# A change to a kernel

A Trainium2 kernel in Tile. Each change is traced through the code before it is run; then its result is given, and at the end why.

## The inputs

From the reference program:

~~~python
D_MODEL = 1024
BATCH = 1
SEQ = 256
DEPTH = 1
CHUNK = 64
N_META = 16
HEAD_DIM = 64
Q_BLOCK = 128
POOL_WINDOWS = (2, 4, 8, 16)
N_POOL_GROUPS = 4
POOL_WIDTH = D_MODEL // 4
POOL_GROUP = POOL_WIDTH // N_POOL_GROUPS
FOX_HEADS = (3 * D_MODEL // 8) // HEAD_DIM
FOX_WIDTH = FOX_HEADS * HEAD_DIM
SB_HEADS = (3 * D_MODEL // 8) // HEAD_DIM
SB_WIDTH = SB_HEADS * HEAD_DIM
MIX_WIDTH = POOL_WIDTH + FOX_WIDTH + SB_WIDTH
IN_WIDTH = POOL_WIDTH + 3 * FOX_WIDTH + FOX_HEADS + 3 * SB_WIDTH
IN_SPLITS = (
    POOL_WIDTH,
    POOL_WIDTH + FOX_WIDTH,
    POOL_WIDTH + 2 * FOX_WIDTH,
    POOL_WIDTH + 3 * FOX_WIDTH,
    POOL_WIDTH + 3 * FOX_WIDTH + FOX_HEADS,
    POOL_WIDTH + 3 * FOX_WIDTH + FOX_HEADS + SB_WIDTH,
    POOL_WIDTH + 3 * FOX_WIDTH + FOX_HEADS + 2 * SB_WIDTH,
)
D_FF = ((8 * D_MODEL // 3 + 255) // 256) * 256
EPS = 1e-6
MIX_WIDTH_2 = D_MODEL
CONV_WIDTH = MIX_WIDTH_2 // 2
CONV_GROUPS = 8
CONV_K = 3
MLSTM_HEADS = 4
CHUNK_2 = 128
def setup_inputs(seed=0):
    out = dict(first_inputs(seed))
    for name, value in second_inputs(seed + 1).items():
        if name != "x":
            out[name + "_2"] = value
    return out
def setup_inputs(seed=0):
    import zlib
    import numpy as np
    out = dict(_drawn_inputs(seed))
    spreads = {}
    factors = {'conv_b_2': 5.061, 'gate_i_bias_2': 8.0, 'mlstm_norm_2': 3.255, 'norm_ffn2_post_2': 3.669}
    for name, (base, spread) in spreads.items():
        noise = np.random.default_rng([zlib.crc32(name.encode()), seed]).standard_normal(out[name].shape)
        drawn = base * np.exp(spread * noise) if base else spread * noise
        out[name] = __import__('jax').numpy.asarray(drawn.astype(out[name].dtype))
    for name, factor in factors.items():
        out[name] = (out[name] * factor).astype(out[name].dtype)
    return out
~~~

## The kernel

This version passes the check below. Parts that the changes do not touch are left out, as marked.

~~~python
from contextlib import ExitStack
import numpy as np
import concourse.bass as bass
import concourse.tile as tile
from concourse import mybir
from concourse._compat import with_exitstack
F32 = mybir.dt.float32
F32R = mybir.dt.float32r
AF = mybir.ActivationFunctionType
ALU = mybir.AluOpType
AX = mybir.AxisListType
PSUM = bass.MemoryType.PSUM
D = 1024
NM = 16
S = 256
T = NM + S
FF = 2816
# ... lines 18 to 20 left out
_C = {}
def _consts():
    p = np.arange(128)[:, None]
    cols = []
    def add(name, a):
        full = np.zeros((128, a.shape[1]), np.float32)
        full[: a.shape[0]] = a
        at = sum(c.shape[1] for c in cols)
        _C[name] = (at, a.shape[1])
        cols.append(full)
# ... lines 31 to 55 left out
    add("nsel2", sel)
    j = np.arange(-128, 256)[None, :]
    add("le", (j <= p))
    x = np.arange(128)[None, :]
    z = np.zeros((128, 128))
    add("mge", np.concatenate([z + NEG, np.where(x >= p, 0.0, NEG), z], 1))
    add("mle", np.concatenate([z, np.where(x <= p, 0.0, NEG), z + NEG], 1))
# ... lines 63 to 68 stand in the diff
        self.extra, self.turn = None, 0
    def put(self, name, ap):
        if name in self.dbg:
            self.nc.sync.dma_start(self.dbg[name], ap)
    def bank(self, name):
        return self.ps.tile([128, 512], F32, tag="b", name=name)
    def c(self, name, rows=128, lo=0, n=None):
        at, w = _C[name]
# ... lines 77 to 86 stand in the diff
        else:
            self.nc.vector.scalar_tensor_tensor(out, src, scale, hi.bitcast(F32), op0=ALU.mult, op1=ALU.subtract)
    def mm3(self, out, l, r, start, stop, skip=False):
        (lh, ll), (rh, rl) = l, r
        mm = self.nc.tensor.matmul
        mm(out, lh, rh, start=start, stop=False, skip_group_check=skip)
        mm(out, lh, rl, start=False, stop=False, skip_group_check=skip)
        mm(out, ll, rh, start=False, stop=stop, skip_group_check=skip)
    def unit(self, srcs, K, C, later=None):
        per = min(K, 1024 // C)
        subs = []
        for k0 in range(0, K, per):
            n = per * C
            raw = self.wraw.tile([128, 1024], F32, tag="raw", name="raw")
            rv = raw[:, :n].rearrange("p (k c) -> p k c", k=per)
            for c0, c1, src in srcs:
                self.nc.sync.dma_start(rv[:, :, c0:c1], src[:, k0 : k0 + per, :])
            sub = self.wsub
            if self.extra is not None:
                self.turn = (self.turn + 1) % 16
# ... lines 107 to 113 stand in the diff
                later.append(split)
            subs.append((h, l))
        def get(k):
            h, l = subs[k // per]
            o = (k % per) * C
            return h[:, o : o + C], l[:, o : o + C]
        return get
    def narrow(self, pool, src, C):
        raw = pool.tile([128, 8, C], F32, name="nraw")
        self.nc.sync.dma_start(raw, src)
        h = pool.tile([128, 8, C], F32R, name="nh")
        l = pool.tile([128, 8, C], F32R, name="nl")
        self.hi(h, raw)
        self.lo(l, raw, h)
        return lambda k: (h[:, k, :], l[:, k, :])
    def rows(self, w, k0, K, c0, C):
        return w[k0 * 128 : (k0 + K) * 128, c0 : c0 + C].rearrange("(k p) c -> p k c", p=128)
    def gain(self, v):
        t = self.gpool.tile([128, D], F32, tag="gain", name="gain")
        self.nc.gpsimd.dma_start(t, v.to_broadcast([128, D]))
        return t
    def rstd(self, ss, n=1):
        nc = self.nc
        ms = self.small.tile([128, n], F32, tag=f"ms{n}", name="ms")
        nc.vector.tensor_scalar(ms, ss, 1.0 / D, EPS, op0=ALU.mult, op1=ALU.add)
        r = self.small.tile([128, n], F32, tag=f"rs{n}", name="rs")
        nc.gpsimd.tensor_tensor(r, ms, self.mhalf[:, 0:1], op=ALU.pow)
# ... lines 141 to 147 stand in the diff
        if len(parts) == 2:
            self.nc.vector.tensor_tensor(ss[:, 0:1], ss[:, 0:1], ss[:, 1:2], op=ALU.add)
        return ss[:, 0:1]
    def to_T(self, src, at, n=128):
        nc = self.nc
        per = 8 if n < 64 else 4
        for k0 in range(0, 8, per):
            tp = self.bank("tp").rearrange("p (k n) -> p k n", k=per)[:, :, :n]
            for k in range(per):
                nc.tensor.transpose(tp[:, k, :], src[:n, (k0 + k) * 128 : (k0 + k + 1) * 128], self.c("ident", n, 0, n))
            dst = self.xh[:, k0 : k0 + per, at : at + n]
            self.hi(dst, tp)
            self.lo(self.xl[:, k0 : k0 + per, at : at + n], tp, dst)
    def x(self, k, half):
        o = NM + 128 * half
        return self.xh[:, k, o : o + 128], self.xl[:, k, o : o + 128]
    def setup(self):
        nc, tc, ctx = self.nc, self.tc, self.ctx
        pool = lambda name, bufs, **k: ctx.enter_context(tc.tile_pool(name=name, bufs=bufs, **k))
        self.ps = pool("ps", 8, space=PSUM)
        self.cp = pool("cp", 1)
        self.small = pool("small", 4)
        self.gpool = pool("gp", 2)
        self.wraw = pool("wraw", 4)
        self.wsub = pool("wsub", 6)
        self.res = pool("res", 1)
        self.xh = self.cp.tile([128, 8, T], F32R, name="xh")
        self.xl = self.cp.tile([128, 8, T], F32R, name="xl")
        self.work = pool("work", 2)
        self.const = self.cp.tile([128, _RAT], F32, name="const")
        self.mhalf = self.cp.tile([128, 1], F32, name="mhalf")
        nc.vector.memset(self.mhalf, -0.5)
        nc.scalar.preload_act_table_set("natural_log_exp_and_others")
        self.epst = self.cp.tile([128, 1], F32, name="epst")
        nc.vector.memset(self.epst, EPS)
        self.onet = self.cp.tile([128, 1], F32, name="onet")
        nc.vector.memset(self.onet, 1.0)
# ... lines 185 to 197 stand in the diff
        for v in ("pool_scale", "fox_out_gain", "sb_out_gain", "conv_b_2", "conv_w_2"):
            src = r128(a[v]) if v != "conv_w_2" else a[v].rearrange("o j (t p) -> (o j t) p", p=128)
            n = src.shape[0]
            nc.sync.dma_start(vr[at : at + n, :], src)
            setattr(self, "at_" + v, at)
            at += n
        tp = self.bank("tpv")
        nc.tensor.transpose(tp[:, :24], vr, self.c("ident", 24, 0, 24))
        self.vec = self.cp.tile([128, 24], F32, name="vec")
# ... lines 207 to 210 left out
    def logsig(self, pool, z, shape, tag):
        nc = self.nc
        t = pool.tile(shape, F32, tag=tag, name=tag + "t")
        nc.scalar.activation(t, z, AF.Abs)
        nc.scalar.activation(t, t, AF.Exp, scale=-1.0)
        nc.scalar.activation(t, t, AF.Ln, bias=self.onet[: shape[0]])
# ... lines 217 to 223 stand in the diff
            pool = lambda name, bufs=1: mix.enter_context(tc.tile_pool(name=name, bufs=bufs))
            bp = pool("b1")
            bw = pool("b1w", 2)
            mm = lambda *a_, **k_: nc.tensor.matmul(*a_, skip_group_check=True, **k_)
            meta = self.gpool.tile([128, D], F32, tag="gain", name="meta")[:NM]
            g1 = self.gpool.tile([128, D], F32, tag="gain", name="gain")
            nc.sync.dma_start(xs[0], a["x"][0:128, :])
            nc.scalar.dma_start(meta, a["meta_tokens"])
            nc.sync.dma_start(g1, a["norm1"].to_broadcast([128, D]))
            nc.scalar.dma_start(self.const[:, :128], a["const"][:, :128])
            nc.sync.dma_start(xs[1], a["x"][128:256, :])
            win = a["w_in"]
            splits = []
            wpool = self.unit([(0, 256, self.rows(win, 0, 8, 0, 256))], 8, 256, splits)
            with tc.manual_schedule(engines={mybir.EngineType.Activation, mybir.EngineType.DVE}):
# ... lines 239 to 266 stand in the diff
                for k in range(8):
                    wh, wl = get(k)
                    self.mm3(ps[:m, : T - n0], (wh[:, c0 : c0 + m], wl[:, c0 : c0 + m]),
                             (xh[:, k, n0:], xl[:, k, n0:]), k == 0, k == 7)
                return ps[:m, : T - n0]
            def wu(c0, C):
                return self.unit([(0, C, self.rows(win, 0, 8, c0, C))], 8, C)
            def split2(name, ps, m, n, scale=1.0, bufs=1):
                h = bp.tile([m, n], F32R, tag=name + "h", name=name + "h", bufs=bufs)
                l = bp.tile([m, n], F32R, tag=name + "l", name=name + "l", bufs=bufs)
                self.hi(h, ps, scale)
                self.lo(l, ps, h, None if scale == 1.0 else scale)
                return h, l
            yh = bp.tile([128, 8, S], F32R, name="y1h")
            yl = bp.tile([128, 8, S], F32R, name="y1l")
            def qkv(c0):
                for i in range(5):
                    C = 256 if i < 4 else 128
                    get = wu(c0 + 256 * i, C)
                    for j in range(C // 128):
                        t = 2 * i + j
                        ps = proj(get, 128 * j, 128, NM if t < 3 else 0)
# ... lines 289 to 292 left out
                        else:
                            v = bp.tile([128, T], F32, tag="vT", name="vT", bufs=4)
# ... lines 295 to 297 left out
            for t in range(2):
                for p in range(2):
                    pair = []
                    for x in "hl":
                        v = bp.tile([128, 192], F32R, name=f"vp{x}{t}{p}")
                        nc.gpsimd.memset(v.bitcast(F32), 0.0)
                        pair.append(v)
                    vpad[t, p] = pair
            def zeroed(nm):
                pair = []
                for x in "hl":
                    t = bp.tile([128, 512], F32R, name=nm + x)
                    nc.gpsimd.memset(t[:, 0:128].bitcast(F32), 0.0)
                    pair.append(t)
# ... lines 312 to 314 left out
            def vpads(vT, nm, p, joint):
                tiles = []
                tp = self.bank("tpv")
                for t in range(2):
                    nc.tensor.transpose(tp[:, 128 * t : 128 * t + 128], vT[:, NM + 128 * t : NM + 128 * (t + 1)], self.c("ident"))
# ... lines 320 to 323 left out
                nc.gpsimd.tensor_copy(vm[0:64, o : o + 16], vT[0:64, 0:NM])
                nc.gpsimd.tensor_copy(vm[64:128, o + 16 : o + 32], vT[64:128, 0:NM])
                nc.tensor.transpose(tp[:w, 256:384], vm, self.c("ident"))
                for t in range(2):
                    vh, vl = vpad[t, p % 2]
                    src = tp[:, 128 * t : 128 * t + 128].rearrange("p (i c) -> p i c", i=2)
                    dst = lambda x: x.rearrange("p (i c) -> p i c", c=64)[:, 0::2, :]
                    self.hi(dst(vh), src)
                    self.lo(dst(vl), src, dst(vh))
                    tiles.append((vh, vl))
                return tiles, split2(f"vmT{p}", tp[:w, 256:384], w, 128)
            def av(o, i, vt, pth, ptl, first):
                for t in (1, 0):
                    vh, vl = vt[t]
                    sl = slice(0, 256) if t else slice(256, 512)
                    self.mm3(o, (vh[:, 64 * i : 64 * i + 128], vl[:, 64 * i : 64 * i + 128]),
                             (pth[:, sl], ptl[:, sl]), first and t == 1, False, True)
            def headnorm1(o):
                sq = bw.tile([128, S], F32, tag="sq", name="sq")
                nc.scalar.activation(sq, o, AF.Square)
                return sq
            def headnorm2(o, sq, gain, k):
# ... lines 346 to 349 left out
                nc.scalar.activation(r, r, AF.Exp, scale=-0.5)
                y = bw.tile([128, S], F32, tag="sq", name="y")
                nc.vector.scalar_tensor_tensor(y, o, gain, r, op0=ALU.mult, op1=ALU.mult)
                self.hi(yh[:, k, :], y)
                self.lo(yl[:, k, :], y, yh[:, k, :])
            pw = bp.tile([128, 2, 128], F32, name="pw")
# ... lines 356 to 360 left out
            def pool_u(t):
# ... lines 362 to 366 left out
                for step in range(2 + 2 * t):
# ... lines 368 to 372 left out
                    if step >= 2 * t:
                        q = slice(0, 64) if step == 2 * t else slice(64, 128)
                        nc.vector.scalar_tensor_tensor(d[q], cur[q, NM:], 1.0 / w, u[q, NM:], op0=ALU.mult, op1=ALU.subtract)
                U[t] = d
            def pool_w(t):
                ps = self.bank("pl")
                nc.tensor.matmul(ps[:, :S], pw[:, t, :], U[t], start=True, stop=True)
                sc = self.col("pool_scale", t)
                nc.scalar.activation(yh[:, t, :], ps[:, :S], AF.Copy, scale=sc)
# ... lines 382 to 388 stand in the diff
            z = bw.tile([6, T], F32, tag="hr", name="flz")
            nc.vector.tensor_scalar(z, fl, fb, None, op0=ALU.add)
            lf = self.logsig(bw, z, [6, T], "P21")
            fox, sb = [], []
            ftiles = qkv(256)
            fox.append(next(ftiles))
            self.constants()
            pool_weights()
            for _ in range(2):
                fox.append(next(ftiles))
            lts = []
            lt = bp.tile([128, 3, 2, 128], F32R, tag="ltkm", name="lt")
            nc.gpsimd.memset(lt.bitcast(F32), 0.0)
            for i, (t0, n) in enumerate(((0, NM), (NM, 128), (NM + 128, 128))):
# ... lines 403 to 405 left out
                src = tp[:n, None, :6].to_broadcast([n, 4, 6])
                self.hi(pair[0][:n, :, 0:6], src)
                self.lo(pair[1][:n, :, 0:6], src, pair[0][:n, :, 0:6])
                lts.append((pair, n, t0))
            for _ in range(2):
                fox.append(next(ftiles))
# ... lines 412 to 416 left out
            C = bp.tile([102, T], F32R, name="C")
            self.hi(C, cps[:102, :T])
            for j in (32, 96):
                self.lo(C[j : j + 6], cps[j : j + 6, :T], C[j : j + 6])
# ... lines 421 to 424 left out
            def f_scores(h):
# ... lines 426 to 432 left out
                sl = slice(64 * i, 64 * i + 64)
                for half in range(2):
# ... lines 435 to 437 left out
                    self.mm3(sp[:, :T], (qh[sl, qs], ql[sl, qs]), (kh[sl], kl[sl]), True, False)
# ... lines 439 to 442 left out
                    nc.vector.tensor_tensor_reduce(s_[:, :w], sp[:, :w], self.c("causal", 128, T - w, w), 1.0, -3e38,
                                                   op0=ALU.add, op1=ALU.max, accum_out=mx)
                    nc.vector.tensor_scalar(mx, mx, -1.0, None, op0=ALU.mult)
                    sm = self.small.tile([128, 1], F32, tag="sm", name="sm")
                    nc.scalar.activation(s_[:, :w], s_[:, :w], AF.Exp, bias=mx, accum_out=sm)
                    nc.vector.reciprocal(sm, sm)
                    nc.vector.tensor_scalar(P2[half][:, i, :], s_[:, NM:w], sm, None, op0=ALU.mult)
                    nc.vector.tensor_scalar(PM[half][:, i, :], s_[:, :NM], sm, None, op0=ALU.mult)
            def f_transpose(h):
# ... lines 452 to 458 left out
                self.hi(pth[:, 128:512], tp[:, :384])
                self.lo(ptl[:, 128:512], tp[:, :384], pth[:, 128:512])
                if i:
# ... lines 462 to 464 left out
                    pmh = bw.tile([32, S], F32R, tag="pmh", name="pmh", bufs=1)
                    pml = bw.tile([32, S], F32R, tag="pml", name="pml", bufs=1)
                    self.hi(pmh, tp[:32, :S])
                    self.lo(pml, tp[:32, :S], pmh)
# ... lines 469 to 482 left out
            T_ = lambda: sb.append(next(stiles))
# ... lines 484 to 514 left out
            km2 = bp.tile([128, 2, 3, 96], F32R, tag="ltkm", name="km")
            nc.gpsimd.memset(km2.bitcast(F32), 0.0)
            for x in range(2):
                km = km2[:, x]
                for p in range(3):
                    for i in range(2):
                        sl = slice(64 * i, 64 * i + 64)
                        at = 16 * (2 * p + i)
                        nc.gpsimd.tensor_copy(km[sl, p, at : at + 16], sb[3 + p][x][sl, 0:NM].bitcast(F32))
                kms.append(km)
            G = {}
            def softplus(z, m, n, tag):
                t = bw.tile([m, n], F32, tag=tag, name="spl")
                nc.scalar.activation(t, z, AF.Abs)
                nc.scalar.activation(t, t, AF.Exp, scale=-1.0)
# ... lines 530 to 532 left out
            def s_meta():
# ... lines 534 to 537 left out
                h_ = bp.tile([96, S], F32R, tag="sMh", name="sMh")
                l_ = bp.tile([96, S], F32R, tag="sMl", name="sMl")
                self.hi(h_, s_)
                self.lo(l_, s_, h_)
# ... lines 542 to 545 left out
            def s_scores(h):
                p, i = divmod(h, 2)
                (qh, ql), (kh, kl) = sb[p], sb[3 + p]
                sl = slice(64 * i, 64 * i + 64)
                z = self.bank("sz")
                for t in (1, 0):
                    zz = z[:, 0:256] if t else z[:, 256:512]
                    ks = slice(NM + 128 * t, NM + 128 * t + 128)
                    self.mm3(zz, (kh[sl, ks], kl[sl, ks]), (qh[sl], ql[sl]), t == 1, False, True)
# ... lines 555 to 561 left out
                self.lo(sl_[:, 128:512], s_, sh[:, 128:512])
            def s_later(h):
# ... lines 564 to 576 left out
                self.lo(al[:, 128:512], e, ah[:, 128:512])
# ... lines 578 to 582 left out
            def s_metaexp():
                e = bw.tile([96, S], F32, tag="hr", name="eM")
                nc.scalar.activation(e, G["zM"], AF.Exp)
                h_ = bp.tile([96, S], F32R, tag="sMh", name="eMh")
                l_ = bp.tile([96, S], F32R, tag="sMl", name="eMl")
                self.hi(h_, e)
                self.lo(l_, e, h_)
# ... lines 590 to 612 left out
            for p in range(3):
                s_norm(p)
            self.put("yh", yh.bitcast(F32))
            self.put("yl", yl.bitcast(F32))
            acc = self.outproj(a["w_out"], yh, yl, range(8))
            for half in range(2):
# ... lines 619 to 625 stand in the diff
        def part(half, i):
            if not 0 <= i < 8:
                return
            k = order[i]
            if half == 0:
                got[i] = self.unit([(0, D, self.rows(w, k, 1, 0, D))], 1, D)
            wh, wl = got[i](0)
            hs = slice(128 * half, 128 * half + 128)
            for n in range(2):
                sl = slice(512 * n, 512 * n + 512)
                self.mm3(acc[half][n], (yh[:, k, hs], yl[:, k, hs]), (wh[:, sl], wl[:, sl]), i == 0, i == 7)
        for i in range(8 + LAG):
# ... lines 638 to 644 stand in the diff
        if True:
            gus, dns, ps, gs, gT, acc, rstd = {}, {}, {}, {}, {}, [None, None], [None, None]
            def load_gu(c):
                if c < NCH:
                    gus[c] = self.unit([(0, 256, self.rows(wg, 0, 8, 256 * c, 256)),
                                        (256, 512, self.rows(wu, 0, 8, up0 + 256 * c, 256))], 8, 512)
            def load_dn(c):
                if 0 <= c < NCH:
                    dns[c] = self.unit([(0, D, self.rows(wd, 2 * c, 2, 0, D))], 2, D)
            def gate_up(half, c, part):
                if not 0 <= c < NCH:
                    return
                if part == 0:
                    ps[half] = self.bank("gu")
                b = ps[half]
                for k in range(4 * part, 4 * part + 4):
                    self.mm3(b, self.x(k, half), gus[c](k), k == 0, k == 7)
                if part == 0:
                    return
                sg = fp.tile([128, 256], F32, tag="sg", name="sg")
                nc.scalar.activation(sg, b[:, 0:256], AF.Silu, scale=rstd[half])
                g = fp.tile([128, 256], F32, tag="g", name="g")
                nc.vector.scalar_tensor_tensor(g, b[:, 256:512], rstd[half], sg, op0=ALU.mult, op1=ALU.mult)
                gs[half] = g
            def transpose(half, c):
                if not 0 <= c < NCH:
                    return
                tp = self.bank("gtp")
                for j in range(2):
                    nc.tensor.transpose(tp[:, 128 * j : 128 * j + 128], gs[half][:, 128 * j : 128 * j + 128], self.c("ident"))
                gh = fp.tile([128, 256], F32R, tag="gh", name="gh")
                gl = fp.tile([128, 256], F32R, tag="gl", name="gl")
                self.hi(gh, tp[:, :256])
                self.lo(gl, tp[:, :256], gh)
                gT[half] = gh, gl
            def down(half, c):
                if not 0 <= c < NCH:
                    return
                if c == 0:
                    acc[half] = [self.bank("acc") for _ in range(2)]
                gh, gl = gT[half]
                for j in range(2):
                    wh, wl = dns[c](j)
                    js = slice(128 * j, 128 * j + 128)
                    for n in range(2):
                        sl = slice(512 * n, 512 * n + 512)
# ... lines 691 to 733 stand in the diff
        if scale != 1.0:
            nc.vector.tensor_scalar(r, r, scale, None, op0=ALU.mult)
        t = self.work.tile([128, D], F32, tag="xn", name="pt")
        for n in range(2):
# ... lines 738 to 744 stand in the diff
        with mix:
# ... lines 746 to 752 stand in the diff
            nc.gpsimd.dma_start(gb[:, 8:16], a["gate_f_bias_2"].to_broadcast([128, 8]))
            hg = bp.tile([128, 512], F32, name="hg")
            nc.gpsimd.dma_start(hg, a["mlstm_norm_2"].to_broadcast([128, 512]))
            z = bp.tile([128, 2, 16], F32, name="gz")
            sgo = [bp.tile([128, 512], F32, name=f"sgo{h}") for h in range(2)]
            vx = [bp.tile([128, 4, 129], F32, name=f"vx{h}") for h in range(2)]
            def tokmajor(ps, get, C, half, ks=range(8)):
                for k in ks:
                    self.mm3(ps[:, :C], self.x(k, half), get(k), k == 0, k == 7)
            def gates(half):
                ps = self.bank("tg")
                tokmajor(ps, gg, 16, half)
                nc.vector.tensor_tensor(z[:, half, :], ps[:, :16], gb, op=ALU.add)
            def values(half):
                ps = self.bank("tv")
                tokmajor(ps, gv, 512, half)
                nc.gpsimd.memset(vx[half][:, :, 128:129], 1.0)
                nc.scalar.copy(vx[half][:, :, 0:128], ps.rearrange("p (h c) -> p h c", h=4))
            def outgate(half, ps):
                nc.scalar.activation(sgo[half], ps, AF.Sigmoid)
# ... lines 773 to 791 stand in the diff
                for k in range(8):
                    wh, wl = get(k)
                    self.mm3(ps[:, :S], (wh[:, c0 : c0 + 128], wl[:, c0 : c0 + 128]),
                             (self.xh[:, k, NM:], self.xl[:, k, NM:]), k == 0, k == 7)
                return ps[:, :S]
            lf = self.logsig(bw, z[:, :, 8:16], [128, 2, 8], "lf")
            lw = [bp.tile([128, 2, 2, 36], F32R, name=f"lw{i}") for i in range(2)]
            liw = bp.tile([128, 2, 36], F32, name="liw")
# ... lines 800 to 802 left out
            for d in range(2):
                cs = slice(32 * d, 32 * d + 4)
                src = lf[:, :, 4 * d : 4 * d + 4]
                self.hi(lw[0][:, :, d, cs], src)
                self.lo(lw[1][:, :, d, cs], src, lw[0][:, :, d, cs])
                nc.vector.tensor_copy(liw[:, :, cs], z[:, :, 4 * d : 4 * d + 4])
            qk = []
            R = bp.tile([128, S], F32, name="R")
            MU = bp.tile([128, S], F32R, name="MU")
            rt = bp.tile([128, 2, 100], F32, name="rt")
            def qk_tiles(u):
                get = self.unit([(0, 256, self.rows(w, 0, 8, 1536 + 256 * u, 256))], 8, 256)
                for j in range(2):
                    ps = featmajor(get, 128 * j)
                    h = bp.tile([128, S], F32R, name=f"qk{u}{j}h")
                    l = bp.tile([128, S], F32R, name=f"qk{u}{j}l")
                    self.hi(h, ps, 1.0 if u else 0.125)
                    self.lo(l, ps, h, None if u else 0.125)
                    qk.append((h, l))
            def gate_rows():
# ... lines 823 to 833 left out
                bT = bp.tile([36, S], F32, name="bT")
# ... lines 835 to 837 left out
                mus = [bp.tile([36, S], F32, name=f"mu{i}") for i in range(2)]
# ... lines 839 to 851 left out
                nc.scalar.activation(R[64:100], R[64:100], AF.Exp, scale=-1.0)
                nc.gpsimd.memset(MU.bitcast(F32), 0.0)
                self.hi(MU[0:36], mu)
                self.lo(MU[64:100], mu, MU[0:36])
# ... lines 856 to 860 left out
            hsum = [bp.tile([128, 4, 128], F32, name=f"hs{i}") for i in range(2)]
            M = {}
            def m_scores(h):
                p, sl = h // 2, slice(64 * (h % 2), 64 * (h % 2) + 64)
                (qh, ql), (kh, kl) = qk[p], qk[2 + p]
                sc = self.bank("sc")
                for c in range(2):
                    ks = slice(128 * c, 128 * c + 128)
                    self.mm3(sc[:, 256 * c : 256 * c + 256], (kh[sl, ks], kl[sl, ks]), (qh[sl], ql[sl]), c == 0, c == 1)
                ss = bw.tile([128, 512], F32, tag="ss", name="ssc")
                nc.scalar.copy(ss, sc)
                for d in range(2):
                    e = self.bank("pe")
                    for c in range(2):
                        ec = e[:, 256 * c : 256 * c + 256]
                        mm(ec, self.c("nsel2", 100, 4 * d + h, 1).to_broadcast([100, 128]), MU[0:100], start=c == 0, stop=False)
# ... lines 877 to 879 left out
                    for c in range(2):
# ... lines 881 to 886 left out
                        nc.vector.tensor_tensor(pt_[:, r0:r1], pt_[:, r0:r1], ss[:, r0:r1], op=ALU.mult)
                    M[h, d] = pt_
            def m_av(h):
                for c in range(2):
# ... lines 891 to 905 left out
                    nc.scalar.activation(hf, nd[:, 0:128], AF.Copy, scale=dn[:, 0:1])
                    nc.vector.scalar_tensor_tensor(hsum[c][:, h, :], nd[:, 256:384], dn[:, 1:2], hf, op0=ALU.mult, op1=ALU.add)
            yh = bp.tile([128, 8, S], F32R, name="y2h")
            yl = bp.tile([128, 8, S], F32R, name="y2l")
            Y = {}
            def m_norm():
                for c in range(2):
                    s4 = self.small.tile([128, 4], F32, tag="s4", name="s4")
                    for h in range(4):
                        nc.scalar.activation(bw.tile([128, 128], F32, tag="hf", name="junk"), hsum[c][:, h, :], AF.Square, accum_out=s4[:, h : h + 1])
                    nc.vector.tensor_scalar(s4, s4, 1.0 / 128, EPS, op0=ALU.mult, op1=ALU.add)
# ... lines 917 to 919 left out
                    for h in range(4):
                        hs_ = slice(128 * h, 128 * h + 128)
                        nc.vector.scalar_tensor_tensor(ym[:, hs_], hsum[c][:, h, :], r4[:, h : h + 1], sgo[c][:, hs_], op0=ALU.mult, op1=ALU.mult)
                    Y[c] = ym
            def m_out():
                for c in range(2):
# ... lines 926 to 929 left out
                    self.hi(yh[:, 4:8, dst], tp)
                    self.lo(yl[:, 4:8, dst], tp, yh[:, 4:8, dst])
            def conv():
                for u in range(2):
                    cs, ys = [], []
                    for part, c0 in enumerate((512, 1024, 0)):
                        get = self.unit([(0, 256, self.rows(w, 0, 8, c0 + 256 * u, 256))], 8, 256)
                        for j in range(2):
                            t = 2 * u + j
                            ps = featmajor(get, 128 * j)
                            if part == 0:
                                c = bw.tile([128, S], F32, tag=f"cg{j}", name="cg")
                                nc.scalar.copy(c, ps)
                                cs.append(c)
                            elif part == 1:
                                up = bw.tile([128, S + 2], F32, tag="cu", name="cu")
                                nc.gpsimd.memset(up[:, 0:1], 0.0)
                                nc.gpsimd.memset(up[:, S + 1 : S + 2], 0.0)
                                nc.vector.tensor_tensor(up[:, 1 : S + 1], ps, cs[j], op=ALU.mult)
                                y = bw.tile([128, S], F32, tag=f"cy{j}", name="cy")
                                nc.vector.tensor_scalar(y, up[:, 0:S], self.col("conv_w_2", t), self.col("conv_b_2", t), op0=ALU.mult, op1=ALU.add)
                                for x in (1, 2):
                                    nc.vector.scalar_tensor_tensor(y, up[:, x : x + S], self.col("conv_w_2", 4 * x + t), y, op0=ALU.mult, op1=ALU.add)
                                ys.append(y)
                            else:
                                y = ys[j]
                                nc.vector.tensor_tensor(y, y, ps, op=ALU.mult)
                                self.hi(yh[:, t, :], y)
                                self.lo(yl[:, t, :], y, yh[:, t, :])
# ... lines 959 to 963 left out
            for _ in range(3):
# ... lines 965 to 981 left out
            for _ in cv:
                pass
            m_out()
            self.put("y2h", yh.bitcast(F32))
            self.put("y2l", yl.bitcast(F32))
            acc = self.outproj(a["w_mix_out_2"], yh, yl, (4, 5, 6, 7, 0, 1, 2, 3))
# ... lines 988 to 993 stand in the diff
        xs = []
# ... lines 995 to 1043 stand in the diff
        Kern(ctx, tc, a, out, dbg).run()
_INS = [
    "x", "meta_tokens", "norm1", "w_in", "forget_bias", "pool_w", "pool_scale", "fox_out_gain", "sb_out_gain",
    "w_out", "norm2", "w_gate", "w_up", "w_down", "final_norm", "norm_ffn1_pre_2", "norm_ffn1_post_2",
    "w_ffn1_in_2", "w_ffn1_out_2", "norm_mix_pre_2", "norm_mix_post_2", "w_mix_in_2", "conv_w_2", "conv_b_2",
    "gate_i_bias_2", "gate_f_bias_2", "mlstm_norm_2", "w_mix_out_2", "norm_ffn2_pre_2", "norm_ffn2_post_2",
    "w_ffn2_in_2", "w_ffn2_out_2",
]
_KEEP = ("conv_w_2", "norm1")
def _aps(nc, inputs):
    arrays, args = {}, {}
    for name in _INS + ["const"]:
        v = _CONST if name == "const" else np.ascontiguousarray(inputs[name])
        arrays[f"in_{name}_dram"] = v
        ap = nc.dram_tensor(f"in_{name}_dram", v.shape, mybir.dt.from_np(v.dtype), kind="ExternalInput").ap()
        if name == "final_norm":
            ap = ap.rearrange("(o n) -> o n", o=1)
        elif len(v.shape) >= 3 and name != "conv_w_2":
# ... lines 1062 to 1064 left out
def kernel(**inputs):
# ... lines 1066 to 1069 left out
    out = nc.dram_tensor("out_0_dram", (1, S, D), F32, kind="ExternalOutput").ap()
# ... lines 1071 to 1074 left out
~~~

## The check

Each version is built for the chip and then run in the instruction-level simulator with its race detector on. The run must end, and the outputs must be finite and agree with the reference within bounds. A version can fail by a data race, a semaphore race, a deadlock, NaN or inf, wrong values, a read of memory that it has not written, or a refusal by the build. The simulator fills memory that was never written with NaN and refuses most reads of bytes that still belong to an earlier tile. Tile gives a tile its slot at its first write; tiles of one tag take their slots in the order in which the code first writes them, while other ready work may be reordered; a deadlock over slots is found when the kernel is built.

## Change 1, to the kernel above

~~~diff
--- before.py
+++ after.py
@@ -63,6 +63,7 @@
     return np.concatenate(cols, 1).astype(np.float32)
 _CONST = _consts()
 _RAT = _C["identr"][0]
+_MAT = _C["nsel2"][0]
 class Kern:
     def __init__(self, ctx, tc, a, out, dbg=None, stop=None):
         self.ctx, self.tc, self.nc, self.a, self.out, self.dbg = ctx, tc, tc.nc, a, out, dbg or {}
@@ -77,10 +78,18 @@
         n = w if n is None else n
         if at < _RAT:
             return self.const[:rows, at + lo : at + lo + n]
-        at -= _RAT
-        return self.constr[:rows, at + lo : at + lo + n]
+        t, at = (self.constr, at - _RAT) if at < _MAT else (self.constm, at - _MAT)
+        return t[:rows, at + lo : at + lo + n]
+    def constants_r(self, pool, name, c0, c1):
+        t = pool.tile([128, c1 - c0], F32R, name=name)
+        for i in range(c0, c1, 1024):
+            w = min(1024, c1 - i)
+            tmp = self.wraw.tile([128, 1024], F32, tag="raw", name="ctmp")
+            self.nc.sync.dma_start(tmp[:, :w], self.a["const"][:, i : i + w])
+            self.nc.vector.tensor_copy(t[:, i - c0 : i - c0 + w], tmp[:, :w])
+        return t
     def hi(self, out, src, scale=1.0):
-        self.nc.scalar.activation(out, src, AF.Copy, scale=scale)
+        return self.nc.scalar.activation(out, src, AF.Copy, scale=scale)
     def lo(self, out, src, hi, scale=None):
         if scale is None:
             self.nc.vector.tensor_tensor(out, src, hi.bitcast(F32), op=ALU.subtract)
@@ -107,7 +116,7 @@
                 sub = self.wsub if self.turn in (0, 3, 6, 8, 11, 13) else self.extra
             h = sub.tile([128, 1024], F32R, tag="wh", name="wh")
             l = sub.tile([128, 1024], F32R, tag="wl", name="wl")
-            split = lambda h=h[:, :n], l=l[:, :n], raw=raw[:, :n]: (self.hi(h, raw), self.lo(l, raw, h))
+            split = lambda h=h[:, :n], l=l[:, :n], raw=raw[:, :n]: (self.hi(h, raw), self.lo(l, raw, h))[0]
             if later is None:
                 split()
             else:
@@ -141,7 +150,7 @@
         return r
     def sumsq(self, parts):
         ss = self.small.tile([128, 2], F32, tag="ss", name="ss")
-        junk = self.work.tile([128, D], F32, tag="xn", name="junk")
+        junk = self.work.tile([128, D], mybir.dt.bfloat16, tag="junk", name="junk", bufs=1)
         for i, src in enumerate(parts):
             w = src.shape[1]
             self.nc.scalar.activation(junk[:, w * i : w * i + w], src, AF.Square, accum_out=ss[:, i : i + 1])
@@ -185,13 +194,7 @@
     def constants(self):
         nc, a = self.nc, self.a
         nc.sync.dma_start(self.const[:, 128:], a["const"][:, 128:_RAT])
-        c1 = _CONST.shape[1]
-        self.constr = self.cp.tile([128, c1 - _RAT], F32R, name="constr")
-        for i in range(_RAT, c1, 1024):
-            w = min(1024, c1 - i)
-            tmp = self.wraw.tile([128, 1024], F32, tag="raw", name="ctmp")
-            nc.sync.dma_start(tmp[:, :w], a["const"][:, i : i + w])
-            nc.vector.tensor_copy(self.constr[:, i - _RAT : i - _RAT + w], tmp[:, :w])
+        self.constr = self.constants_r(self.cp, "constr", _RAT, _MAT)
         vr = self.cp.tile([24, 128], F32, name="vr")
         r128 = lambda v: v.rearrange("o (t p) -> (o t) p", p=128)
         at = 0
@@ -217,7 +220,7 @@
         r = pool.tile(shape, F32, tag=tag, name=tag + "r")
         nc.vector.scalar_tensor_tensor(r, z, 0.0, t, op0=ALU.min, op1=ALU.subtract)
         return r
-    def block1_mix(self, xs):
+    def block1_mix(self, xs, done):
         nc, tc, a = self.nc, self.tc, self.a
         mix = ExitStack()
         with mix:
@@ -239,28 +242,30 @@
                 todo = {}
                 def stats(i, src, n):
                     ss = self.small.tile([128, 1], F32, tag="ss1", name="ss")
-                    xn = self.work.tile([128, D], F32, tag="xn", name="xn1")
-                    nc.scalar.activation(xn[:n], src, AF.Square, accum_out=ss[:n])
+                    junk = self.wraw.tile([128, D], F32, tag="raw", name="junk")
+                    nc.scalar.activation(junk[:n], src, AF.Square, accum_out=ss[:n])
                     nc.vector.tensor_scalar(ss[:n], ss[:n], 1.0 / D, EPS, op0=ALU.mult, op1=ALU.add)
                     r = self.small.tile([128, 1], F32, tag="rs1", name="rs")
                     nc.gpsimd.tensor_tensor(r[:n], ss[:n], self.mhalf[:n], op=ALU.pow)
-                    todo[i] = src, n, r, xn
+                    todo[i] = src, n, r
                 def scaled(i):
-                    src, n, r, xn = todo[i]
+                    src, n, r = todo[i]
+                    xn = self.work.tile([128, D], F32, tag="xn", name="xn1")
                     for j in range(2):
                         sl = slice(512 * j, 512 * j + 512)
                         nc.vector.scalar_tensor_tensor(xn[:n, sl], src[:, sl], r[:n], g1[:n, sl], op0=ALU.mult, op1=ALU.mult)
+                    return xn
                 stats(0, xs[0], 128)
                 stats(2, meta, NM)
-                scaled(0)
-                scaled(2)
-                self.to_T(todo[0][3], NM)
-                self.to_T(todo[2][3], 0, NM)
+                x0 = scaled(0)
+                xm = scaled(2)
                 stats(1, xs[1], 128)
-                scaled(1)
+                self.to_T(x0, NM)
+                self.to_T(xm, 0, NM)
+                x1 = scaled(1)
                 splits[0]()
-                self.to_T(todo[1][3], NM + 128)
-                splits[1]()
+                self.to_T(x1, NM + 128)
+                tail = splits[1]()
             xh, xl = self.xh, self.xl
             def proj(get, c0, m, n0):
                 ps = self.bank("pj")
@@ -382,7 +387,8 @@
                 nc.vector.scalar_tensor_tensor(yl[:, t, :], ps[:, :S], sc, yh[:, t, :].bitcast(F32), op0=ALU.mult, op1=ALU.subtract)
             pool_u(0)
             pool_u(1)
-            gl = self.narrow(bp, self.rows(win, 0, 8, 1408, 6), 6)
+            with tc.issue_after(tail.ins):
+                gl = self.narrow(bp, self.rows(win, 0, 8, 1408, 6), 6)
             fl = proj(gl, 0, 6, 0)
             fb = bp.tile([6, 1], F32, name="fb")
             nc.sync.dma_start(fb, a["forget_bias"].rearrange("o h -> h o"))
@@ -619,7 +625,7 @@
                 for n in range(2):
                     sl = slice(512 * n, 512 * n + 512)
                     nc.vector.tensor_tensor(xs[half][:, sl], xs[half][:, sl], acc[half][n], op=ALU.add)
-        return xs
+                done(half)
     def outproj(self, w, yh, yl, order):
         acc = [[self.bank("acc") for _ in range(2)] for _ in range(2)]
         got = {}
@@ -638,7 +644,7 @@
             part(0, i)
             part(1, i - LAG)
         return acc
-    def ffn(self, pre, wg, wu, wd, up0, done):
+    def ffn(self, xn, wg, wu, wd, up0, done):
         nc, tc = self.nc, self.tc
         NCH = FF // 256
         fp = self.fp
@@ -691,43 +697,53 @@
                         self.mm3(acc[half][n], (gh[:, js], gl[:, js]), (wh[:, sl], wl[:, sl]), c == 0 and j == 0, c == NCH - 1 and j == 1)
                 if c == NCH - 1:
                     done(half, acc[half])
-            rstd[0] = pre(0)
-            for c in range(NCH + 1):
+            def pre(half):
+                t, rstd[half] = xn[half]
+                self.to_T(t, NM + 128 * half)
+            pre(0)
+            L = NCH - 1
+            for c in range(NCH):
                 load_gu(c)
                 gate_up(0, c, 0)
                 load_dn(c - 1)
-                if c < NCH:
-                    transpose(0, c - 1)
-                    gate_up(0, c, 1)
-                    down(0, c - 1)
-                else:
-                    transpose(0, c - 1)
+                transpose(0, c - 1)
+                gate_up(0, c, 1)
+                down(0, c - 1)
                 if c == 1:
-                    rstd[1] = pre(1)
-                gate_up(1, c - 1, 0)
-                if c == NCH:
-                    down(0, c - 1)
-                transpose(1, c - 2)
-                gate_up(1, c - 1, 1)
-                down(1, c - 2)
-            transpose(1, NCH - 1)
-            down(1, NCH - 1)
-    def gained(self, h, g, half):
+                    pre(1)
+                if c < L:
+                    gate_up(1, c - 1, 0)
+                    transpose(1, c - 2)
+                    gate_up(1, c - 1, 1)
+                    down(1, c - 2)
+            load_dn(L)
+            gate_up(1, L - 1, 0)
+            transpose(1, L - 2)
+            transpose(0, L)
+            gate_up(1, L - 1, 1)
+            down(1, L - 2)
+            down(0, L)
+            gate_up(1, L, 0)
+            transpose(1, L - 1)
+            gate_up(1, L, 1)
+            down(1, L - 1)
+            transpose(1, L)
+            down(1, L)
+    def gained(self, h, g):
         nc = self.nc
         xn = self.work.tile([128, D], F32, tag="xn", name="xn")
         for j in range(2):
             sl = slice(512 * j, 512 * j + 512)
             nc.vector.tensor_tensor(xn[:, sl], h[:, sl], g[:, sl], op=ALU.mult)
-        self.to_T(xn, NM + 128 * half)
-        return self.rstd(self.sumsq([h]))
-    def normed(self, h, g, half):
+        return xn, self.rstd(self.sumsq([h]))
+    def normed(self, h, g):
         nc = self.nc
         r = self.rstd(self.sumsq([h]))
         xn = self.work.tile([128, D], F32, tag="xn", name="xn")
         for j in range(2):
             sl = slice(512 * j, 512 * j + 512)
             nc.vector.scalar_tensor_tensor(xn[:, sl], h[:, sl], r, g[:, sl], op0=ALU.mult, op1=ALU.mult)
-        self.to_T(xn, NM + 128 * half)
+        return xn
     def post(self, x, banks, g, scale):
         nc = self.nc
         r = self.rstd(self.sumsq(banks))
@@ -738,7 +754,7 @@
             sl = slice(512 * n, 512 * n + 512)
             nc.vector.scalar_tensor_tensor(t[:, sl], banks[n], r, g[:, sl], op0=ALU.mult, op1=ALU.mult)
             nc.vector.tensor_tensor(x[:, sl], x[:, sl], t[:, sl], op=ALU.add)
-    def mixer2(self, xs):
+    def mixer2(self, xs, xn, done):
         nc, tc, a = self.nc, self.tc, self.a
         mix = ExitStack()
         mm = nc.tensor.matmul
@@ -746,7 +762,6 @@
             pool = lambda name, bufs=1: mix.enter_context(tc.tile_pool(name=name, bufs=bufs))
             bp = pool("b2")
             bw = pool("b2w", 2)
-            gm = self.gain(a["norm_mix_pre_2"])
             w = a["w_mix_in_2"]
             gb = bp.tile([128, 16], F32, name="gb")
             nc.gpsimd.dma_start(gb[:, 0:8], a["gate_i_bias_2"].to_broadcast([128, 8]))
@@ -773,19 +788,20 @@
                 nc.gpsimd.tensor_tensor(sgo[half], sgo[half], hg, op=ALU.mult)
             gg = self.narrow(bp, self.rows(w, 0, 8, 3072, 16), 16)
             gv = self.unit([(0, 512, self.rows(w, 0, 8, 2048, 512))], 8, 512)
-            self.normed(xs[0], gm, 0)
+            self.to_T(xn[0], NM)
             values(0)
-            self.normed(xs[1], gm, 1)
+            self.constm = self.constants_r(bp, "constm", _MAT, _CONST.shape[1])
             go = self.unit([(0, 512, self.rows(w, 0, 8, 2560, 512))], 8, 512)
             po = [self.bank("to") for _ in range(2)]
             tokmajor(po[0], go, 512, 0, range(4))
+            gates(0)
+            self.to_T(xn[1], NM + 128)
             values(1)
             tokmajor(po[0], go, 512, 0, range(4, 8))
             outgate(0, po[0])
             tokmajor(po[1], go, 512, 1)
             outgate(1, po[1])
             tc.keep_in_program_order(nc.scalar.preload_act_table_set("natural_log_exp_and_others"))
-            gates(0)
             gates(1)
             def featmajor(get, c0):
                 ps = self.bank("fm")
@@ -988,6 +1004,7 @@
             g = self.gain(a["norm_mix_post_2"])
             for half in range(2):
                 self.post(xs[half], acc[half], g, 1.0)
+                done(half)
     def run(self):
         nc, a, tc = self.nc, self.a, self.tc
         self.setup()
@@ -995,49 +1012,52 @@
         for half in range(2):
             x = self.res.tile([128, D], F32, name=f"x{half}")
             xs.append(x)
-        self.block1_mix(xs)
-        for half in range(2):
-            self.put(f"h1_{half}", xs[half])
-        g2 = self.gain(a["norm2"])
-        gf = []
+        xn, gain = {}, {}
         ffn = ExitStack()
+        def named(name):
+            if name not in gain:
+                gain[name] = self.gain(a[name])
+            return gain[name]
         def open_ffn():
             self.fp = ffn.enter_context(tc.tile_pool(name="ffn", bufs=2))
             self.extra = ffn.enter_context(tc.tile_pool(name="wsub2", bufs=9))
         def close_ffn():
             self.extra = None
             ffn.close()
-        open_ffn()
-        def done(half, banks):
+        def after_mix1(half):
+            self.put(f"h1_{half}", xs[half])
+            xn[half] = self.gained(xs[half], named("norm2"))
+        def after_ffn(half, banks):
             x = xs[half]
-            if not gf:
-                gf.append(self.gain(a["final_norm"]))
             for n in range(2):
                 sl = slice(512 * n, 512 * n + 512)
                 nc.vector.tensor_tensor(x[:, sl], x[:, sl], banks[n], op=ALU.add)
             r = self.rstd(self.sumsq([x]))
             for n in range(2):
                 sl = slice(512 * n, 512 * n + 512)
-                nc.vector.scalar_tensor_tensor(x[:, sl], x[:, sl], r, gf[0][:, sl], op0=ALU.mult, op1=ALU.mult)
+                nc.vector.scalar_tensor_tensor(x[:, sl], x[:, sl], r, named("final_norm")[:, sl], op0=ALU.mult, op1=ALU.mult)
             self.put(f"h2_{half}", x)
-        self.ffn(lambda half: self.gained(xs[half], g2, half), a["w_gate"], a["w_up"], a["w_down"], 0, done)
-        for n in (1, 2):
-            g = self.gain(a[f"norm_ffn{n}_pre_2"])
-            gp = []
-            def done(half, banks):
-                if not gp:
-                    gp.append(self.gain(a[f"norm_ffn{n}_post_2"]))
-                self.post(xs[half], banks, gp[0], 0.5)
-                self.put(f"h{2 * n + 1}_{half}", xs[half])
-                if n == 2:
-                    nc.sync.dma_start(self.out[128 * half : 128 * half + 128, :], xs[half])
-            self.ffn(lambda half: self.gained(xs[half], g, half), a[f"w_ffn{n}_in_2"], a[f"w_ffn{n}_in_2"], a[f"w_ffn{n}_out_2"], FF, done)
-            close_ffn()
-            if n == 1:
-                self.mixer2(xs)
-                open_ffn()
-                for half in range(2):
-                    self.put(f"h4_{half}", xs[half])
+            xn[half] = self.gained(x, named("norm_ffn1_pre_2"))
+        def after_ffn1(half, banks):
+            self.post(xs[half], banks, named("norm_ffn1_post_2"), 0.5)
+            self.put(f"h3_{half}", xs[half])
+            xn[half] = self.normed(xs[half], named("norm_mix_pre_2"))
+        def after_mix2(half):
+            self.put(f"h4_{half}", xs[half])
+            xn[half] = self.gained(xs[half], named("norm_ffn2_pre_2"))
+        def after_ffn2(half, banks):
+            self.post(xs[half], banks, named("norm_ffn2_post_2"), 0.5)
+            self.put(f"h5_{half}", xs[half])
+            nc.sync.dma_start(self.out[128 * half : 128 * half + 128, :], xs[half])
+        self.block1_mix(xs, after_mix1)
+        open_ffn()
+        self.ffn(xn, a["w_gate"], a["w_up"], a["w_down"], 0, after_ffn)
+        self.ffn(xn, a["w_ffn1_in_2"], a["w_ffn1_in_2"], a["w_ffn1_out_2"], FF, after_ffn1)
+        close_ffn()
+        self.mixer2(xs, xn, after_mix2)
+        open_ffn()
+        self.ffn(xn, a["w_ffn2_in_2"], a["w_ffn2_in_2"], a["w_ffn2_out_2"], FF, after_ffn2)
+        close_ffn()
 @with_exitstack
 def tile_two_blocks(ctx: ExitStack, tc: tile.TileContext, a, out, dbg=None):
     with tc.manual_schedule(engines={mybir.EngineType.PE}):
~~~

### Trace

1. The hunks, in order.
- `_MAT` marks the column where `nsel2` starts.
- `c()` sends columns at or above `_MAT` to a new tile `constm`; `constants_r` is the old copy loop (tag `raw`).
- `hi` and `split` return the ScalarE instruction.
- `sumsq` junk becomes bf16, tag `junk`, bufs=1, pool `work`: 2 KiB more per partition.
- `constr` shrinks to `_RAT:_MAT`.
- Block 1 head: junk moves to tag `raw` (4 slots); `xn` is created in `scaled`; `stats(1)` moves up.
- `narrow` goes under `issue_after(tail.ins)`.
- `done(half)` is called after each residual add.
- `ffn`: `pre` only transposes; the tail is rewritten.
- `gained` and `normed` return `xn` without transposing.
- `mixer2`: `constm` in `b2`, `gates(0)` earlier, `done(half)`.
- `run`: callbacks, cached gains (tag `gain`, 2 slots); `xn` (tag `xn`, 2 slots) now lives across phases.

2. Constants. `nsel2`, `le`, `mge`, `mle` are the printed names from `_MAT` on; `le` is 384 wide, the masks 384 each. The printed reader `self.c("nsel2", 100, ...)` sits in `m_scores`, after `self.constm = ...`, which writes every column through `tensor_copy`. The readers of `le`, `mge`, `mle` are left out. The copy into F32R is the old instruction with a new destination, SBUF to SBUF on VectorE.

3. `sumsq` junk. ScalarE writes bf16 into SBUF, columns 0:512 and 512:1024 for two banks, 0:1024 for one source. Nothing reads it; `accum_out` goes to the F32 `ss`. Each junk tile is released after its own writes, so one slot turns over freely.

4. Block 1 head, tag `raw`. `unit(..., 8, 256, splits)` has `per = 4`, so two raw tiles wait for `splits[0]` and `splits[1]`. Junk 0 and junk 2 take slots three and four. Junk 1 needs one back; junk 0 has no reader, so its slot frees when its Square ends. No cycle. Tag `xn`: `x0`, `xm` take both slots; `x1` is written in `scaled(1)`, after `self.to_T(x0, NM)` in the code, whose transposes free `x0`. On VectorE the `lo` ops of `to_T(x0)` and `to_T(xm)` stand before `scaled(1)`, which closes it.

5. `issue_after`. The `hi` inside `narrow` runs on ScalarE and gets an edge behind the `hi` of `splits[1]`, an earlier instruction in the code; the edge points backward only.

6. After block 1. `after_mix1(0)` writes X0, `after_mix1(1)` writes X1; no other `xn` tile is live, and `sumsq` no longer takes one. Gain `norm2` reuses the slot of `meta` or `g1`, both finished. `pre(0)` reads X0 at the start of `ffn`, `pre(1)` reads X1 at `c == 1`. The rstd tiles (tag `rs1`, 4 slots) live through one ffn: two held, with at most two new ones per callback. At `after_ffn(0)`: rstd[0] has its last use in `gate_up(0, L, 1)`; rstd[1] is live, plus `r` and the new rstd: three or four slots. It fits.

7. ffn tail, NCH = 11, L = 10. Trip c=0: gate_up(0,0). Trip c=1: down(0,0), pre(1), gate_up(1,0). Trip c=9: down(0,8), gate_up(1,8), transpose(1,7), down(1,7). Trip c=10: gate_up(0,10), down(0,9). Tail: gate_up(1,9), transpose(1,8) reads `gs[1]` before part 1 overwrites the name, down(1,8), down(0,10), gate_up(1,10), down(1,9), down(1,10). Every chunk appears once per half. Tag `g`: g(1,8) and g(0,10) are live, both transposed before g(1,9) is written. Tag `gh`: (1,8) and (0,10) are live, both consumed before transpose(1,9). PSUM: four `acc`, one `gu`, two `gtp`, seven of eight at most. Is the shared dict `xn` clobbered? `done(0)` overwrites `xn[0]` long after `pre(0)`, and `rstd` is a local list. The values hold.

8. `after_ffn`. Half 0: gain `final_norm`, then `norm_ffn1_pre_2` in the slot of `norm2`, whose readers ended in step 6; X0' is written. Half 1 writes X1'. X0 and X1 were consumed, and no `pt` tile is involved: two live tiles in two slots.

9. `after_ffn1`, tag `xn`. Half 0: `post` writes `pt` A, released after `tensor_tensor(x, x, t)`; `normed` writes N0. Half 1: `pt` B is written while N0 is held until `self.to_T(xn[0], NM)` in `mixer2`; N1 follows. Does B find a slot? Slots come from a free pool at first write: A and N0 use two, A is released, B takes A's slot, B is released, N1 takes it. Never more than two live. Even a wait on N0 is tested: its transposes overwrite `xh` columns 16:144, last read by gate_up(0,10), and come after down(1,10) on PE; down(1,10) needs no `xn` slot, and `post(1)` feeds no PE work before them. But `mixer2` opens pools after `close_ffn()`; `to_T` uses only `ps`, `xh`, `xl`, `const`, which are long-lived. No cycle arises.

10. Gains in `after_ffn1`: `norm_ffn1_post_2` and `norm_mix_pre_2` are each read by both halves and need both slots; `final_norm` and `norm_ffn1_pre_2` finished in step 8. In `mixer2`, `norm_mix_post_2` and `norm_ffn2_pre_2` replace them after `normed(1)`; `norm_ffn2_post_2` replaces `norm_mix_post_2`. Two live at each point.

11. `mixer2` order. `values(0)`, `tokmajor(po[0], ..., 0, range(4))` and `gates(0)` read half 0 only, written by `to_T(xn[0])`. `values(1)` follows `to_T(xn[1], NM + 128)`. `po[0]` stays open in its own bank while `tg`, `tp`, `tv` use others; the Trainium skill, page PSUM — Partial Sum Buffer, states that a first matmul clears the bits of its own bank only. Weight slots: `gv` is K=8, C=512, `per = 2`, four subs, and `go` four more, against `wsub` of 6 with `extra` None. `range(4)` needs go subs 0 and 1: six in all. Subs 2 and 3 wait for `values(1)`, which precedes `range(4, 8)` on PE. Their `hi` and `lo` stand in the code before `gates(0)` and the `hi`/`lo` of `to_T(xn[1])`, which `values(1)` needs; the manual schedule over `mixer2` names PE only, so ScalarE and VectorE may run that ready work first. The `ctmp` tiles are written before the go raws and drain at once, leaving two waiting raws in four slots. `gates(0)` needs only `gg`, `gb` and a bank.

12. End of `mixer2`: A, G0, B, G1 on tag `xn` repeat step 9 with the same count. `pre(0)` of the last ffn reads G0; `after_ffn2` stores both halves.

13. Space. `constm` (over 4.5 KiB) leaves `cp` and enters `b2`; junk adds 2 KiB. In the mixer2 phase the net is +2 KiB; the full total cannot be formed from the printed lines.

14. Weighing. No certain fault was found. Possible ones, ranked: a slot deadlock on tag `xn` or `wh` at build, then space in the mixer2 phase. The riskiest new access is `pt` B while N0 is held; the final `tensor_tensor(x[:, sl], x[:, sl], t[:, sl], op=ALU.add)` of half 0 releases A and closes it. The forecast is a pass.

Verdict before the run: it passes the check (chance of passing: 70 in 100).

### Result

The version passed the check.

## Why change 1 passed

A near version deadlocked:

~~~text
DeadlockException: Deadlock detected!
Tile wh_5173 (needed by I-5175, InstActivation from kernel.py::92) is waiting for a slot of tag 'wh' (without tag= or offset=, a tile's tag is its name) of pool 'wsub' (bufs=6); all of that tag's slots are held by wh_5089, wh_5095, wh_5101, wh_5107, wh_5161, wh_5167.
Tile cu_6060 (needed by I-6061, InstMemset from kernel.py::961) is waiting for a slot of tag 'cu' (without tag= or offset=, a tile's tag is its name) of pool 'b2w' (bufs=2); all of that tag's slots are held by cu_5656, cu_5693.
[cut]
~~~

From that version to this one:

~~~diff
--- before.py
+++ after.py
@@ -794,9 +794,10 @@
             go = self.unit([(0, 512, self.rows(w, 0, 8, 2560, 512))], 8, 512)
             po = [self.bank("to") for _ in range(2)]
-            tokmajor(po[0], go, 512, 0)
-            outgate(0, po[0])
+            tokmajor(po[0], go, 512, 0, range(4))
             gates(0)
             self.to_T(xn[1], NM + 128)
             values(1)
+            tokmajor(po[0], go, 512, 0, range(4, 8))
+            outgate(0, po[0])
             tokmajor(po[1], go, 512, 1)
             outgate(1, po[1])
~~~

The place that the near version tests is tag `wh` of pool `wsub` (bufs=6) in `mixer2`, where `self.extra` is None. `gv` and `go` each have K=8, C=512, so `per = 2` and four subs each: eight `wh` tiles for six slots. All four `gv` subs stay held until `values(1)` has read them, so only two `go` subs fit before that.

PE is under `tc.manual_schedule`, and the deadlock is consistent with matmuls staying in code order. `tokmajor(po[0], go, 512, 0, range(4))` reads only go subs 0 and 1; `range(4, 8)` stands after `values(1)`, which frees the `gv` slots first.

The near version ran `tokmajor(po[0], go, 512, 0)` over all eight k before `values(1)`. At k=4 it needs the third go sub, whose slot only `values(1)` can free, and that is behind it on PE. The message fits: wh_5173 waits, needed by an activation (the `hi` split), while six tiles hold the slots, likely four of `gv` (wh_5089 to wh_5107) and two of `go` (wh_5161, wh_5167). The `cu` wait is likely downstream.

The rule comes from code and message: once all of a tag's slots are held, a new tile gets a slot only when a holder's last use, read or write, has finished, and a slot cycle is found at build, so no program results. This change moved `gates(0)` and the half-1 transpose, now `to_T(xn[1])`, between these lines; `values(1)` and the split into `range(4)` and `range(4, 8)` stood there before the change and were kept.

The trace in hindsight. The forecast was right. Step 11 decided it: four `gv` subs plus two `go` subs fill the six `wsub` slots, and `range(4, 8)` follows `values(1)` on PE. Step 14 named `pt` B on tag `xn` as the riskiest access; the near version shows that the `wh` slots deadlock under a small reorder; no run shown compares them with the `xn` slots. Step 2 rested on left-out readers of `le`, `mge`, `mle`; step 11 assumed ScalarE and VectorE may run the `to_T(xn[1])` split ahead of the waiting go splits; step 13 formed no space total. The pass settles all three for the build and the simulator, and also the slot doubts on `xn`, `wh` and `gain`. A chip run: not run.

To carry over. When matmul groups are reordered on a PE kept in program order, count for each weight tag the tiles that must be live at every point against `bufs`, and check that the reader that frees a slot stands before the matmul that needs the new tile.
